# A change to a kernel

A Trainium2 kernel in raw Bass. Each change is traced through the code before it is run; then its result is given, and at the end why.

## The inputs

From the reference program:

~~~python
D_MODEL = 1024
BATCH = 1
SEQ = 256
DEPTH = 2
MEM_LEN = 256
HEAD_DIM = 64
MIX_WIDTH = 2 * D_MODEL
SSD_WIDTH = MIX_WIDTH // 2
RWKV_WIDTH = MIX_WIDTH - SSD_WIDTH
SSD_HEADS = SSD_WIDTH // HEAD_DIM
SSD_GROUPS = 2
SSD_STATE = 128
SSD_CONV = 4
SSD_CHUNK = 128
SSD_XBC = SSD_WIDTH + 2 * SSD_GROUPS * SSD_STATE
SSD_IN = SSD_WIDTH + SSD_XBC + SSD_HEADS
RWKV_HEADS = RWKV_WIDTH // HEAD_DIM
RWKV_DECAY_LORA = 64
RWKV_ICLR_LORA = 64
RWKV_GATE_LORA = 128
RWKV_IN = 3 * RWKV_WIDTH + RWKV_DECAY_LORA + RWKV_ICLR_LORA + RWKV_GATE_LORA
EVEN_IN = SSD_IN + RWKV_IN
MOBA_HEADS = D_MODEL // HEAD_DIM
MOBA_BLOCK = 256
MOBA_TOPK = 3
MOBA_QBLOCK = 128
XATTN_HEADS = 4
XATTN_HEAD_DIM = D_MODEL // XATTN_HEADS
FFN_RAW = -(-8 * D_MODEL // 3)
FFN_HIDDEN = -(-FFN_RAW // 256) * 256
N_EVEN = (DEPTH + 1) // 2
N_ODD = DEPTH // 2
DEEPNORM_ALPHA = (2 * DEPTH) ** 0.25
DEEPNORM_BETA = (8 * DEPTH) ** -0.25
LN_EPS = 1e-5
RMS_EPS = 1e-5
RWKV_LNX_EPS = 64e-5
GRID_W = 64
def setup_inputs(seed=0):
    out = dict(first_inputs(seed))
    for name, value in second_inputs(seed + 1).items():
        if name != "x":
            out[name + "_2"] = value
    return out
def setup_inputs(seed=0):
    import zlib
    import numpy as np
    out = dict(_drawn_inputs(seed))
    spreads = {}
    factors = {'ada_b_2': 3.432,
     'norm_mix_2': 6.793,
     'norm_ffn_2': 6.605,
     'conv_b1_2': 8.0,
     'conv_dw_b_2': 8.0,
     'conv_norm_2': 8.0}
    for name, (base, spread) in spreads.items():
        noise = np.random.default_rng([zlib.crc32(name.encode()), seed]).standard_normal(out[name].shape)
        drawn = base * np.exp(spread * noise) if base else spread * noise
        out[name] = jnp.asarray(drawn.astype(out[name].dtype))
    for name, factor in factors.items():
        out[name] = (out[name] * factor).astype(out[name].dtype)
    return out
~~~

## The kernel

This version passes the check below. Parts that the changes do not touch are left out, as marked.

~~~python
import math
from contextlib import ExitStack, contextmanager
import numpy as np
import concourse.bass as bass
from concourse import mybir
F32 = mybir.dt.float32
F32R = mybir.dt.float32r
ACT = mybir.ActivationFunctionType
ALU = mybir.AluOpType
AX = mybir.AxisListType
P = 128
D = 1024
DT = D // P
T = 256
C = 128
NC = T // C
HD = 64
NH = D // HD
XBC_T = 12
RW_T = 26
FFN_T = 22
SLOT = 16 * P
RING = 4
PIECE = 8 * P
PIECES = 2
ALPHA = 4.0 ** 0.25
EPS5, EPS6, LNX_EPS = 1e-5, 1e-6, 64e-5
KAPPA = math.exp(-0.5)
CONV_W = 31
PAD = CONV_W // 2
NEG = -1e30
VECTORS = [
# ... lines 33 to 42 left out
NVEC = _o
CONSTS = ["ident", "ones", "ones_model", "ones_half", "head_sum", "head_mean", "upper_strict", "upper",
          "low0"] + [f"lev{k}" for k in range(7)] + ["swap", "cond_sum"]
COFF = {n: i * P for i, n in enumerate(CONSTS)}
# ... lines 47 to 60 left out
def attention_masks():
    q = np.arange(P)[:, None, None] + P * np.arange(2)[None, :, None]
    k = np.arange(T)[None, None, :]
    return np.where(k <= q, 0.0, NEG).astype(np.float32).reshape(P, 2 * T)
# ... lines 65 to 69 left out
    def tiles(a):
        return a.reshape(-1, P, T).transpose(1, 0, 2).reshape(P, -1)
    dist = np.concatenate([tiles(fwd), tiles(bwd), tiles(seen_f), tiles(seen_b)], axis=1)
# ... lines 73 to 80 left out
    return dist.astype(np.float32), np.concatenate(order, axis=1).astype(np.float32)
class Tok:
    def __init__(self, clock, n, loop):
        self.clock, self.n, self.loop = clock, n, loop
class Count:
    def __init__(self, sem, inc=1):
        self.sem, self.inc, self.n, self.loop = sem, inc, 0, None
    def mark(self, ins):
        ins.then_inc(self.sem, self.inc)
        self.n += self.inc
        return Tok(self, self.n, self.loop)
    def here(self):
        return Tok(self, self.n, self.loop)
    def value(self, n):
        return Tok(self, n, self.loop)
class Matrix:
    def __init__(self, name, slabs, kt=8, mo=2, row0=0):
        self.name, self.slabs, self.kt, self.mo, self.row0 = name, slabs, kt, mo, row0
        self.size = kt * mo * P
        self.half = (kt * mo + 1) // 2
    def words(self, part):
        return (0, self.half * P) if part == 0 else (self.half * P, self.size)
class Loop:
    def __init__(self, index, count, per):
        self.index, self.count, self.per, self.open = index, count, per, True
SIDE = 12
M_IN_Z, M_IN_XBC, M_IN_RW = Matrix("w_in", 4), Matrix("w_in", 6, row0=4), Matrix("w_in", 13, row0=10)
M_ADA = Matrix("w_ada", 48)
M_MIX0 = Matrix("w_mix0", 8, 16, 1)
M_KV, M_XQ, M_XO = ([Matrix(f"{w}{l}", n) for l in range(2)] for w, n in (("w_kv", 8), ("w_xq", 4), ("w_xo", 4)))
M_W13 = [Matrix(f"w13_{l}", 22) for l in range(2)]
M_W2 = [Matrix(f"w2_{l}", 16, 11, 1) for l in range(2)]
M_Q, M_K, M_V = (Matrix("w_qkv", 4, row0=4 * i) for i in range(3))
M_AOUT = Matrix("w_aout", 4)
# ... lines 115 to 117 left out
M_RQ, M_RK, M_RV, M_RG = (Matrix("w_ret", n, row0=r) for n, r in ((4, 0), (4, 4), (8, 8), (8, 16)))
M_ROUT = Matrix("w_rout", 8, 16, 1)
M_GU1, M_DOWN1 = Matrix("gu_1", 22), Matrix("down_1", 16, 11, 1)
class Build:
# ... lines 122 to 134 left out
    def sem(self, name):
        return self.ctx.enter_context(self.nc.semaphore(name))
    def wait(self, e, *toks):
        for t in toks:
            if t is None:
                continue
            if isinstance(t, (list, tuple)):
                self.wait(e, *t)
                continue
            key = (e, t.clock)
            lp = t.loop
            if lp is not None and not lp.open:
                t, lp = Tok(t.clock, t.n + (lp.count - 1) * lp.per.get(t.clock, 0), None), None
            if lp is None:
                if t.n <= 0 or self.seen.get((key, None), 0) >= t.n:
                    continue
                self.seen[(key, None)] = t.n
                self.eng[e].wait_ge(t.clock.sem, t.n)
            else:
                if self.seen.get((key, lp), -1 << 30) >= t.n:
                    continue
                self.seen[(key, lp)] = t.n
                per = lp.per.get(t.clock, 0)
                assert t.n >= 1, "a wait that may be negative"
                self.eng[e].wait_ge(t.clock.sem, lp.index * per + t.n if per else t.n)
    def run(self, e, fn, *a, after=(), chain=True, **kw):
        self.wait(e, *(after if isinstance(after, (list, tuple)) else (after,)))
        if chain:
            self.wait(e, self.c[e].here())
        return self.c[e].mark(fn(*a, **kw))
    def V(self, op, *a, **kw):
        return self.run("dve", OPS[op](self.nc.vector), *a, **kw)
    def G(self, op, *a, **kw):
        return self.run("pool", OPS[op](self.nc.gpsimd), *a, **kw)
    def A(self, out, in_, func, **kw):
        return self.run("act", self.nc.scalar.activation, out, in_, func, **kw)
    def mm(self, out, lhsT, rhs, start, stop):
        return self.nc.tensor.matmul(out, lhsT, rhs, start=start, stop=stop)
    def pe(self, ins):
        return self.c["pe"].mark(ins)
    def fetched(self):
        return sum(c.n for c in self.slot_full) // 16
    def before(self, e):
        c = self.c[e]
        return Tok(c, self.start[c], c.loop)
    def all(self):
        return [c.here() for c in self.c.values()] + [self.slab_out.here(), self.loads.here(), self.piece_done.here()]
    def join(self, *engines):
        for e in engines or ("pe", "act", "dve", "pool"):
            self.wait(e, *self.all())
# ... lines 185 to 199 left out
OPS = {
# ... lines 201 to 203 left out
    "reciprocal": lambda e: e.reciprocal, "scan": lambda e: e.tensor_tensor_scan,
}
def cols(ap, n):
    return ap.rearrange("p (t o) -> p t o", o=1).broadcast_to([ap.shape[0], ap.shape[1], n])
def rows(ap, t):
    return ap.rearrange("p (o n) -> p o n", o=1).broadcast_to([ap.shape[0], t, ap.shape[1]])
def tiles(ap, n):
    return ap.rearrange("p (t n) -> p t n", n=n)
def program(nc, dram, out, taps=None):
    with ExitStack() as ctx:
        _program(Build(nc, ctx), dram, out, taps or {})
def _program(b, dram, out, taps):
# ... lines 216 to 218 left out
    V, G, A, mm = b.V, b.G, b.A, b.mm
    def sb(cols_, stack=keep, name="t", dt=F32):
        names[0] += 1
        return stack.enter_context(nc.sbuf_tensor(f"{name}_{names[0]}", [P, cols_], dt))
    class Split:
        def __init__(self, words, stack, name="x"):
            self.hi, self.lo = sb(words, stack, name + "_hi", F32R), sb(words, stack, name + "_lo", F32R)
        def __getitem__(self, sl):
            return self.hi[:, sl], self.lo[:, sl]
        def set(self, src, lo=0, after=()):
            w = src.shape[-1]
            t = A(self.hi[:, lo:lo + w], src, ACT.Copy, after=after, chain=False)
            return V("tensor_tensor", self.lo[:, lo:lo + w], src, self.hi[:, lo:lo + w].bitcast(F32),
                     ALU.subtract, after=[t], chain=False)
    vec = sb(NVEC, name="vectors")
    con = sb(P * len(CONSTS), name="constants")
    X = sb(DT * T, name="x")
# ... lines 236 to 238 left out
    psum = keep.enter_context(nc.psum_tensor("psum", [P, 8, 512], F32))
    def vv(name, lo=0, n=None):
        o, c = VOFF[name]
        return vec[:, o + lo:o + (c if n is None else lo + n)]
    def cc(name):
        return con[:, COFF[name]:COFF[name] + P]
    def load(dst, src, name=None):
        count = b.loads
        if name:
            count = Count(b.sem("load_" + name), 16)
            b.counts.append(count)
        return count.mark((nc.scalar if name else nc.sync).dma_start(dst, src))
    def tap(name, ap):
        if name in taps:
            b.wait("sp", *b.all())
            b.wait("sp", load(taps[name], ap))
            b.join()
# ... lines 256 to 258 left out
    def fetch(m, j):
        slot = b.fetched() % RING
        src = dram[m.name][m.row0 + j, :, :] if isinstance(j, int) else \
            dram[m.name][bass.ds(j + m.row0, 1), :, :].rearrange("s p n -> p (s n)")
        return b.slot_full[slot].mark(nc.sync.dma_start(ring[slot][:, 0:m.size], src))
    def round_piece(m, part):
        lo, hi = m.words(part)
        h = pieces[b.piece_hi.n % PIECES]
        return b.piece_hi.mark(nc.scalar.activation(h.hi[:, 0:hi - lo], ring[(b.fetched() - 1) % RING][:, lo:hi], ACT.Copy))
    def rest_of_piece(m, part):
        lo, hi = m.words(part)
        h = pieces[b.piece_lo.n % PIECES]
        return b.piece_lo.mark(nc.vector.tensor_tensor(
            h.lo[:, 0:hi - lo], ring[(b.fetched() - 1) % RING][:, lo:hi], h.hi[:, 0:hi - lo].bitcast(F32), ALU.subtract))
    def mm3(out, a, c, start, stop):
        for q, (l, r) in enumerate(((a[0], c[0]), (a[0], c[1]), (a[1], c[0]))):
            ins = mm(out, l, r, start and q == 0, stop and q == 2)
        return ins
    def multiply(m, x, n, part, first_bank, k0=0, start=True, stop=True):
        h = pieces[b.piece_done.n % PIECES]
        for t in range(m.half) if part == 0 else range(m.half, m.kt * m.mo):
            mt, k = t // m.kt, t % m.kt
            at_ = mt * n
            out_ = psum[:, first_bank + at_ // 512, at_ % 512:at_ % 512 + n]
            w = h[slice((t - m.half * part) * P, (t - m.half * part + 1) * P)]
            ins = mm3(out_, w, x(k + k0), start and k == 0, stop and k == m.kt - 1)
        return b.piece_done.mark(ins)
    def multiply_tokens(m, x, n, part, first_bank, **kw):
        h = pieces[b.piece_done.n % PIECES]
        for tt in range(n // P):
            out_ = psum[:, first_bank + tt // 2, (tt % 2) * 256:(tt % 2) * 256 + 256]
            for k in range(4):
                xk = tuple(a[:, tt * P:tt * P + P] for a in x(4 * part + k))
                ins = mm3(out_, xk, h[slice(k * 256, k * 256 + 256)], part == 0 and k == 0 and tt % 2 == 0,
                          part == 1 and k == 3 and tt % 2 == 1)
        return b.piece_done.mark(ins)
    def multiply_kv(m, x, n, part, first_bank, **kw):
        if part == 0:
            return multiply(m, x, n, 0, first_bank, stop=False)
        h = pieces[b.piece_done.n % PIECES]
        for tt in range(T // P):
            for k in range(DT):
                xk = tuple(a[:, tt * P:tt * P + P] for a in x(k))
                ins = mm3(psum[:, first_bank, T + tt * P:T + tt * P + P], xk, h[slice(k * P, k * P + P)],
                          False, tt == T // P - 1 and k == DT - 1)
        return b.piece_done.mark(ins)
    def multiply_conditions(part, bk):
        h = pieces[b.piece_done.n % PIECES]
        for k in range(4):
            c4 = cond4[:, 4 * (4 * part + k):4 * (4 * part + k) + 4]
            for q, w in enumerate((h.hi, h.lo)):
                ins = mm(psum[0:4, bk, 0:256], c4, w[:, k * 256:k * 256 + 256],
                         part == 0 and k == 0 and q == 0, part == 1 and k == 3 and q == 1)
        return b.piece_done.mark(ins)
    def slot_free():
        return b.piece_lo.value(2 * (b.fetched() - RING + 1))
    def piece_free():
        return b.piece_done.value(b.piece_hi.n - PIECES + 1)
    def piece_ready():
        return b.piece_lo.value(b.piece_done.n + 1)
    def leave(e, fn, *a, after=(), chain=False, **kw):
        b.wait(e, *(after if isinstance(after, (list, tuple)) else (after,)))
        if chain:
            b.wait(e, b.c[e].here())
        ins = fn(*a, **kw)
        ins.then_inc(b.slab_out.sem, b.slabs_a_result)
        b.slab_out.n += b.slabs_a_result
        return b.slab_out.here()
    b.slabs_a_result = 1
    b.prepared = None
    def prepare_first(m):
        b.wait("sp", slot_free())
        full = fetch(m, 0)
        for part in range(2):
            b.wait("act", full, piece_free())
            b.wait("dve", round_piece(m, part))
            rest_of_piece(m, part)
        b.prepared = m
    def linear(m, x, n, evac, then=None, product=multiply, halves=1, mid=None):
        nb = max(1, (m.mo * n + 511) // 512)
        depth = (4 if halves == 1 else 2) // nb
        base = b.slab_out.n
        b.wait("pe", b.slab_out.here())
        b.slabs_a_result = halves
        if b.prepared is None:
# ... lines 344 to 381 left out
    def at(ap, j, width):
        return ap[:, bass.ds(j * width, width)]
    def bank(i, lo=0, n=512):
        return psum[:, i, lo:lo + n]
    def mean_over(src, n, matrix, nt, group, b0=4):
        outs = []
        for gidx in range(nt // group):
            off = gidx * n
            o = psum[:, b0 + off // 512, off % 512:off % 512 + n]
            for k in range(group):
                t = gidx * group + k
                ins = mm(o, cc(matrix), src[:, t * n:t * n + n], k == 0, k == group - 1)
            outs.append(o)
        return b.pe(ins), outs
    def rsqrt(dst, src, eps, tmp, after=()):
        V("tensor_scalar", tmp, src, eps, None, ALU.add, after=after)
        t = A(tmp, tmp, ACT.Sqrt, after=[b.c["dve"].here()])
        return V("reciprocal", dst, tmp, after=[t])
# ... lines 400 to 404 left out
    EPS_COL = {EPS5: eps_cols[:, 0:1], EPS6: eps_cols[:, 1:2]}
# ... lines 406 to 450 left out
    def layer_norm(gain, shift, layer, split=None, meanwhile=None):
        return norm(X, X, T, EPS5, lambda k: vv(gain, 8 * layer + k, 1), lambda k: vv(shift, 8 * layer + k, 1), split, centre=True, meanwhile=meanwhile)
    def residual_linear(m, x, then, halves=1):
        b.join()
        width = m.mo * T
        def evac(j, ap, tok):
            xs = at(X, j, width)
            leave("dve", nc.vector.scalar_tensor_tensor, xs, xs, ALPHA, ap, ALU.mult, ALU.add, after=[tok])
        linear(m, x, T, evac, then, halves=halves)
        b.join()
    def copy_out(dst, width=512, e="act"):
        def evac(j, ap, tok):
            if e == "act":
                leave("act", nc.scalar.activation, at(dst, j, width), ap, ACT.Copy, after=[tok])
            else:
                leave("dve", nc.vector.tensor_copy, at(dst, j, width), ap, after=[tok])
        return evac
    def copy_tokens(dst, nt, total):
        def evac(j, ap, tok):
            d = dst.rearrange("p (t c) -> p t c", c=total)[:, :, bass.ds(j * 256, 256)]
            leave("act", nc.scalar.activation, d, ap.rearrange("p (t c) -> p t c", c=256), ACT.Copy, after=[tok])
        return evac
    def feature(x, n, lo=0, width=None, ready=None):
        def operand(k):
            if ready:
                b.wait("pe", ready[k * len(ready) // DT])
            return x[slice(k * n + lo, k * n + lo + (width or n))]
        return operand
    def softmax_rows(S, n_rows, width, scale, mx, sm, after):
        V("tensor_reduce", mx, S, AX.X, ALU.max, after=after)
        t = V("tensor_scalar", mx, mx, -scale, None, ALU.mult)
        for r in range(n_rows):
            t2 = A(S[:, r, :], S[:, r, :], ACT.Exp, bias=mx[:, r:r + 1], scale=scale,
                   accum_out=sm[:, r:r + 1], after=[t], chain=False)
        V("reciprocal", sm, sm, after=[t2])
        return V("tensor_tensor", S, S, cols(sm, width), ALU.mult)
# ... lines 487 to 492 left out
                def evac(j, ap, tok):
                    ph = b.piece_done.n // 2 % 2
                    gt, pr = gate[:, ph * n:ph * n + n], prod[:, ph * n:ph * n + n]
                    t = A(gt, ap[:, 0:n], ACT.Silu, chain=False,
                          after=[tok, Tok(b.slab_out, b.slab_out.n - 1, b.slab_out.loop)])
                    t = leave("dve", nc.vector.tensor_tensor, pr, gt, ap[:, n:2 * n], ALU.mult, after=[t])
                    t = A(at(h.hi, j, n), pr, ACT.Copy, after=[t], chain=False)
                    V("tensor_tensor", at(h.lo, j, n), pr, at(h.hi, j, n).bitcast(F32), ALU.subtract,
                      after=[t], chain=False)
# ... lines 502 to 507 left out
    def ev_ada(j, ap, tok):
        bk = 7
        ph = b.piece_done.n // 2 % 2
        row = ada_rows[0:4, ph * 256:ph * 256 + 256]
        t = A(row, ap[0:4, :], ACT.Copy, after=[tok], chain=False)
        b.wait("pe", t)
        for m in range(2):
            ins = mm(bank(bk, 256 + 2 * m, 2), row[:, m * P:m * P + P], sel, True, True)
        bias = cols(vv("ada_b")[:, bass.ds(j * 2, 2)], 2)
        leave("dve", nc.vector.tensor_tensor, tiles(at(mods, j, 4), 2), tiles(bank(bk, 256, 4), 2), bias,
              ALU.add, after=[b.pe(ins)])
    FB = ExitStack()
    with ExitStack() as L0:
# ... lines 521 to 529 left out
        with ExitStack() as S1:
            Z = sb(DT * T, S1, "z")
            XBC = sb(XBC_T * (T + 3), S1, "xbc")
            XC = sb(XBC_T * T, S1, "xc")
            RW = S1.enter_context(ExitStack())
# ... lines 535 to 549 left out
            def ev_z(j, ap, tok):
                leave("act", nc.scalar.activation, at(Z, j, 512), ap, ACT.Silu, after=[tok])
            def padded(dst, pad):
                def evac(j, ap, tok):
                    d = tiles(dst[:, :], T + pad)[:, bass.ds(j * 2, 2), pad:T + pad]
                    leave("act", nc.scalar.activation, d, tiles(ap, T), ACT.Copy, after=[tok])
                return evac
# ... lines 557 to 564 left out
            def ev_rw(j, ap, tok):
# ... lines 566 to 574 left out
                for w in range(4):
# ... lines 576 to 578 left out
                    else:
                        V("scalar_tensor_tensor", o, src, wk, o, ALU.mult, ALU.add)
            b.wait("dve", b.slab_out.here())
            b.wait("pool", zero)
            linear(M_IN_RW, feature(xs_, T), T, ev_rw, mid={"pool": 3, "dve": 4})
# ... lines 584 to 588 left out
            XD_ = sb(2 * D, S1, "x_dt")
# ... lines 590 to 594 left out
            def log1p_exp_neg_abs(x, w1, w2, w3):
                V("tensor_scalar", w1, x, -1.0, None, ALU.mult)
                V("tensor_tensor", w1, w1, x, ALU.min)
                t = A(w1, w1, ACT.Exp, after=[b.c["dve"].here()])
                t = V("tensor_scalar", w2, w1, 1.0, None, ALU.add, after=[t])
                t = A(w3, w2, ACT.Ln, after=[t])
                V("tensor_scalar", w2, w2, -1.0, 1e-30, ALU.add, ALU.max, after=[t])
                V("reciprocal", w2, w2)
                V("tensor_tensor", w2, w2, w1, ALU.mult)
                return V("tensor_tensor", w3, w3, w2, ALU.mult, after=[t])
# ... lines 605 to 615 left out
            YD = mix[:, :]
            V("tensor_tensor", tiles(YD, T), tiles(XC[:, 0:DT * T], T), cols(vv("ssd_d"), T), ALU.mult)
            b.join()
            AE, EA = tmp[:, 0:16 * C], XBC[:, 0:16 * C]
            SEG = sb(16 * C, S1, "seg")
            XDT, XDD = XD_[:, 0:D], tmp[:, 16 * C:16 * C + D]
# ... lines 622 to 690 left out
            rsd = sb(4 * T, S1, "rstd")
# ... lines 692 to 698 left out
        with ExitStack() as S2:
# ... lines 700 to 702 left out
            SG, CS, KK, BV = (sb(N8, S2, n) for n in ("sig_w", "cum", "kk", "b_vec"))
# ... lines 704 to 707 left out
            SQ, AK = sb(N8, scratch, "squares"), sb(N8, scratch, "a_scaled")
# ... lines 709 to 727 left out
            t_ak = G("tensor_tensor", tiles(AK[:, :], T), tiles(AK[:, :], T), cols(vv("k_a"), T), ALU.mult)
            b.wait("pe", t_sg, t_sq)
            t_n, _ = mean_over(SQ[:, :], T, "head_sum", DT, 1, 0)
            t = V("memset", on[:, :], 1.0)
# ... lines 732 to 750 left out
            PB = S2.enter_context(ExitStack())
# ... lines 752 to 769 left out
            def pair_steps(i, w):
# ... lines 771 to 777 left out
                DE = w.DE[:, :]
# ... lines 779 to 807 left out
                for q, src in enumerate((VP[:, 0:C], VP[:, C:T], KB[:, 0:C], KB[:, T:T + C])):
                    ins = nc.tensor.transpose(bank(w.bank_tr, q * P, P), src, cc("ident"))
                t_tr = b.pe(ins)
                for e in range(2):
                    p_ = slice(64 * e, 64 * e + 64)
                    for c in range(NC):
                        ins = mm(bank(1 + e, c * 256, 256), KB[p_, c * C:c * C + C], AR[p_, c * 256:c * 256 + 256], True, True)
                t_gk = b.pe(ins)
                V("tensor_tensor", t4, gb4[:, :, 0, :], rows(cc("lev0"), 4), ALU.mult, after=[t_m], chain=False)
                V("tensor_tensor", x4, x4, rows(cc("ident"), 4), ALU.add, chain=False, after=[t_i1])
                t_x = V("tensor_tensor", t4, t4, rows(cc("ident"), 4), ALU.add)
                t_tb = A(TR[:, :], bank(w.bank_tr), ACT.Copy, after=[t_tr], chain=False)
                t_t = t_gkm = V("tensor_tensor", tiles(GK[:, :], 256), two(1), rows(up2, 4), ALU.mult, after=[t_gk], chain=False)
                grams_out[0] = t_gkm
                yield
                for lev in range(1, 7):
# ... lines 824 to 827 left out
                    t_p = b.pe(ins)
                    t_c = A(T1[:, :], bank(L0_), ACT.Copy, after=[t_p], chain=False)
                    if lev < 6:
                        t_l = G("tensor_tensor", tiles(ML[:, ((lev + 1) % 2) * 4 * C:((lev + 1) % 2 + 1) * 4 * C], C),
                                gb4[:, :, 0, :], rows(cc(f"lev{lev + 1}"), 4), ALU.mult, after=[t_p], chain=False)
                    yield
                    b.wait("pe", t_c)
# ... lines 835 to 845 left out
                for c in range(NC):
# ... lines 847 to 851 left out
                    for e in range(2):
                        ins = mm(bank(L0_, e * 64, 64), gk4[:, 2 * e + c, 0, :], v_c[:, e * 64:e * 64 + 64], c == 0, e == 1 or c == 0)
                    t = A(R0, bank(L0_, 0, P), ACT.Copy, after=[b.pe(ins)], chain=False)
                    for e in range(2):
                        mm(bank(by, e * P, P), v_c, gk4[:, 2 * e + c, 1, :], e == 0, False)
# ... lines 857 to 862 left out
                    for e in range(2):
                        ins = mm(bank(L0_, 128 + e * 64, 64), XT[:, (2 * e + c) * C:(2 * e + c) * C + C],
                                 R0[:, e * 64:e * 64 + 64], True, True)
                    t = A(SA, bank(L0_, 128, P), ACT.Copy, after=[b.pe(ins)], chain=False)
                    yield
                    b.wait("pe", t)
                    if c == 0:
                        ins = mm(bank(L2_, 0, P), TR[:, 384:512], SA, False, True)
                        t_s = V("scalar_tensor_tensor", ST, bank(L2_, 0, P), fac[:, bass.ds(i * 2 + w.p, 1)], cc("head_sum"),
                                ALU.mult, ALU.mult, after=[b.pe(ins)], chain=False)
                    for e in range(2):
                        ins = mm(bank(by, e * P, P), SA, gb4[:, 2 * e + c, 1, :], False, e == 1)
                    t_y = b.pe(ins)
                    for e in range(2):
                        p_ = slice(64 * e, 64 * e + 64)
                        V("tensor_scalar", CS[p_, bass.ds(i * (2 * T) + (w.p * T + c * C), C)], psum[p_, by, e * P:e * P + P], 1.0, None,
                          ALU.mult, after=[t_y], chain=False)
                    yield
            def side_steps(i):
                for u in range(SIDE):
# ... lines 883 to 888 left out
                    yield
                    b.wait("pe", b.slab_out.here())
                    for part in range(2):
                        b.wait("pe", piece_ready())
# ... lines 893 to 897 left out
            per.update({c: 16 * SIDE // RING for c in b.slot_full})
            with b.loop(DT // 2, per) as i:
                streams = [side_steps(i), pair_steps(i, pairs[0]), pair_steps(i, pairs[1])]
                next(streams[1])
                while streams:
                    for st in list(streams):
                        if next(st, 1) == 1:
                            streams.remove(st)
            tap("ywkv", CS[:, :])
            Y = CS[:, :]
            b.join()
            PB.close()
            ms = Split(16 * T, S2, "mixed")
            eight = psum[:, 0:4, :].rearrange("p b n -> p (b n)")
            t_m, _ = mean_over(Y, T, "head_mean", DT, 1, 0)
            V("tensor_tensor", KK[:, :], Rr, Kr, ALU.mult)
            t_rk = V("tensor_tensor", tiles(KK[:, :], T), tiles(KK[:, :], T), cols(vv("r_k"), T), ALU.mult)
            t = V("tensor_tensor", Y, Y, eight, ALU.subtract, after=[t_m])
            t_sq = A(SG[:, :], Y, ACT.Square, after=[t])
            b.wait("pe", t_rk)
            t_b, _ = mean_over(KK, T, "head_sum", DT, 1, 4)
            b.wait("pe", t_sq)
            t_v, _ = mean_over(SG, T, "head_mean", DT, 1, 0)
            t = A(BV[:, :], eight, ACT.Ln, bias=eps_cols[:, 4:5], after=[t_v])
            t_r = A(BV[:, :], BV[:, :], ACT.Exp, scale=-0.5)
            V("tensor_tensor", KK[:, :], Vr, psum[:, 4:8, :].rearrange("p b n -> p (b n)"), ALU.mult, after=[t_b])
            b.wait("pe", t)
# ... lines 925 to 928 left out
            V("tensor_tensor", Y, Y, BV[:, :], ALU.mult, after=[t_r])
            t = b.c["dve"].here()
            for k in range(DT):
                yk = Y[:, k * T:k * T + T]
                if k % 2:
                    t_a = A(yk, yk, ACT.Identity, scale=vv("lnx_g", k, 1), bias=vv("lnx_b", k, 1), after=[t], chain=False)
                else:
                    V("tensor_scalar", yk, yk, vv("lnx_g", k, 1), vv("lnx_b", k, 1), ALU.mult, ALU.add, after=[t], chain=False)
            V("tensor_tensor", Y, Y, KK[:, :], ALU.add, after=[t_a])
            t = V("tensor_tensor", Y, Y, eight, ALU.mult, after=[t_g])
            tap("yrwkv", Y)
            ms.set(Y, DT * T, after=[t])
            residual_linear(M_MIX0, feature(ms, T), M_KV[0])
# ... lines 942 to 946 left out
    def ev_kv(j, ap, tok):
        A(at(Kall, j, T), ap[:, 0:T], ACT.Copy, after=[tok], chain=False)
        d = tiles(Vall[:, :], D)[:, :, bass.ds(j * P, P)]
        leave("act", nc.scalar.activation, d, tiles(ap[:, T:2 * T], P), ACT.Copy)
    def after_mix(layer, after_=None):
        with ExitStack() as s:
            Q, O, xs_ = sb(DT * T, s, "q"), Split(DT * T, s, "o"), Split(DT * T, s)
            ready = layer_norm("mix_g", "mix_b", layer, xs_,
                               meanwhile=None if layer else lambda: Mx.set(Kall[:, :], after=[raw_mem]))
            tap(f"mix{layer}", X[:, :])
            b.join()
            linear(M_KV[layer], feature(Mx, T), T, ev_kv, M_XQ[layer], product=multiply_kv, mid={"act": 1})
            linear(M_XQ[layer], feature(xs_, T), T, copy_out(Q), M_XO[layer])
            b.join()
            S = sb(8 * T, s, "probs")
            PT = sb(8 * T, s, "probs_t")
# ... lines 963 to 969 left out
            t = b.pe(ins)
            t = A(S[:, :], psum[:, 0:4, :].rearrange("p b n -> p (b n)"), ACT.Copy, after=[t])
            t = softmax_rows(tiles(S[:, :], T), 8, T, 256 ** -0.5, st[:, 0:8], st[:, 8:16], [t])
            b.wait("pe", t)
            for h in range(4):
                for qt in range(2):
                    for kt in range(2):
                        ins = nc.tensor.transpose(bank(4 + h, kt * T + qt * P, P),
                                                  S[:, (2 * h + qt) * T + kt * P:(2 * h + qt) * T + kt * P + P], cc("ident"))
            t = A(PT[:, :], psum[:, 4:8, :].rearrange("p b n -> p (b n)"), ACT.Copy, after=[b.pe(ins)])
            b.wait("pe", t)
            for k in range(DT):
# ... lines 982 to 986 left out
            residual_linear(M_XO[layer], feature(O, T), M_W13[layer])
        with ExitStack() as s:
            xs_ = Split(DT * T, s)
            ready = layer_norm("xa_g", "xa_b", layer, xs_)
            tap(f"xa{layer}", X[:, :])
            ffn([M_W13[layer]], xs_, T, [M_W2[layer]],
                lambda w2, h, then: residual_linear(w2, feature(h, T), then, halves=2), (M_Q, M_C1)[layer], ready)
        layer_norm("ffn_g", "ffn_b", layer, after_)
        b.join()
        tap(f"ffn{layer}", X[:, :])
    L1 = ExitStack()
    xs_ = Split(DT * T, L1)
    after_mix(0, xs_)
    with L1 as s:
        Q, K, O = (sb(DT * T, s, n) for n in ("q", "k", "o"))
# ... lines 1002 to 1010 left out
        S, PT = sb(8 * T, s, "probs"), sb(8 * T, s, "probs_t")
        st = sb(16, s, "stats")
        b.wait("dve", tm)
        S3 = S[:, :].rearrange("p (h q k) -> p h q k", h=4, q=2)
        with b.loop(4, {b.c["pe"]: 3, b.c["act"]: 12, b.c["dve"]: 10}) as i:
            t1 = A(Qs[:, :], at(Q, i, 2 * T), ACT.Copy, chain=False, after=[b.before("pe")])
            t2 = A(tiles(Vs[:, :], 256), tiles(Vt[:, :], D)[:, :, bass.ds(i * 256, 256)], ACT.Copy, chain=False)
            t3 = V("tensor_copy", Ks[:, :], at(K, i, 2 * T), after=[b.before("pe")], chain=False)
            b.wait("pe", t1, t2, t3, b.before("dve"))
            for h in range(4):
                p_ = slice(64 * (h % 2), 64 * (h % 2) + 64)
                for qt in range(2):
                    ins = mm(bank(h, qt * T, T), Qs[p_, (h // 2) * T + qt * P:(h // 2) * T + qt * P + P],
                             Ks[p_, (h // 2) * T:(h // 2) * T + T], True, True)
            t = b.pe(ins)
            for h in range(4):
                t = V("tensor_tensor", S[:, h * 2 * T:(h + 1) * 2 * T], bank(h), am[:, :], ALU.add, after=[t, t2], chain=False)
            t = softmax_rows(tiles(S[:, :], T), 8, T, HD ** -0.5, st[:, 0:8], st[:, 8:16], [t])
            b.wait("pe", t)
            for h in range(4):
                for qt in range(2):
                    for kt in range(2):
                        ins = nc.tensor.transpose(bank(4 + h, kt * T + qt * P, P),
                                                  S[:, (2 * h + qt) * T + kt * P:(2 * h + qt) * T + kt * P + P], cc("ident"))
            t = A(PT[:, :], psum[:, 4:8, :].rearrange("p b n -> p (b n)"), ACT.Copy, after=[b.pe(ins)], chain=False)
            b.wait("pe", t)
            for h in range(4):
# ... lines 1038 to 1042 left out
            for hh in range(2):
                p_ = slice(64 * hh, 64 * hh + 64)
                src = psum[p_, 0:4, 0:T].rearrange("p (a e) n -> p a e n", e=2)[:, :, hh, :]
                if hh == 0:
                    t_o = V("tensor_copy", Oi[p_, :, :], src, after=[t], chain=False)
                else:
                    A(Oi[p_, :, :], src, ACT.Copy, after=[t, t_o], chain=False)
        b.join()
        xs_.set(O[:, :])
# ... lines 1052 to 1054 left out
    R = sb(DT * 2 * T, name="streams")
# ... lines 1056 to 1062 left out
    def mod(layer, part, lo=0, n=16):
        o = layer * 96 + part * 16 + lo
        return mods[:, o:o + n]
    def modulate(src, dst, ns, layer, gain, part, work=None):
        with ExitStack() as s:
            gm = sb(16, s, "gain")
            b.join()
            V("tensor_scalar", gm[:, :], mod(layer, part + 1), 1.0, None, ALU.add)
            t = V("tensor_tensor", tiles(gm[:, :], 2), tiles(gm[:, :], 2), cols(vv(gain, 8 * layer, 8), 2), ALU.mult)
            col = (lambda k: k) if ns == 2 else (lambda k: 2 * k + 1)
            return norm(src, None, ns * T, EPS6, lambda k: gm[:, col(k):col(k) + 1], lambda k: mod(layer, part, col(k), 1),
                 dst, work=work)
    def gated_linear(m, x, then, layer, part):
        b.join()
        width, mo = m.mo * 2 * T, m.mo
        with ExitStack() as s:
            tmp = sb(4 * width, s)
            def evac(j, ap, tok):
                tm = tmp[:, 0:width]
                gates = mods[:, bass.ds(layer * 96 + part * 16 + j * (2 * mo), 2 * mo)]
                t = V("tensor_tensor", tiles(tm, T), tiles(ap, T), cols(gates, T), ALU.mult,
                      after=[tok, b.slab_out.here()], chain=False)
                leave("dve", nc.vector.tensor_tensor, at(R, j, width), at(R, j, width), tm, ALU.add, after=[t])
            linear(m, x, 2 * T, evac, then, mid={"dve": 1})
            b.join()
    with ExitStack() as s:
        W2 = 2 * T
        PW = T + 2 * PAD
        hm = Split(DT * W2, s, "modulated")
        YP = sb(DT * 2 * PW, s, "glu_padded")
# ... lines 1093 to 1098 left out
        def ev_glu(j, ap, tok):
            ph = (b.piece_done.n // 2 - 1) % 4
            gt = sg[:, ph * W2:ph * W2 + W2]
            n = b.slab_out.n
            t = A(gt, ap[:, W2:2 * W2], ACT.Sigmoid, bias=vec[:, bass.ds(j + (ob + 8), 1)], chain=False,
                  after=[tok, Tok(b.slab_out, n - 3, b.slab_out.loop)])
            leave("dve", nc.vector.scalar_tensor_tensor, yp3[:, bass.ds(j * 2, 2), PAD:PAD + T],
                  tiles(ap[:, 0:W2], T), vec[:, bass.ds(j + ob, 1)], tiles(gt, T), ALU.add, ALU.mult, after=[t])
# ... lines 1107 to 1110 left out
        PE_N = DT - PE_0
        diag = [sb(PE_N * P, s, "diagonals") for _ in range(2)]
        prod = sb(W2, s, "tap_product")
        def taps_of(k, first, last, old):
# ... lines 1115 to 1118 left out
            for q in range(PE_N):
                t = V("tensor_scalar", d[:, q * P:q * P + P], cc("ident"), w_(PE_0 + q), None, ALU.mult,
                      after=[old], chain=False)
            b.wait("pe", t)
# ... lines 1123 to 1126 left out
            for t in range(DVE_N):
# ... lines 1128 to 1130 left out
                else:
                    V("scalar_tensor_tensor", a_t, src(t), w_(t), a_t, ALU.mult, ALU.add, chain=False)
            b.dw_sum = b.c["dve"].here()
            t = DVE_N
            a_t = tiles(at(acc, t, W2), T)
# ... lines 1136 to 1144 left out
        n_loop = (CONV_W - 3) // 2
        with b.loop(n_loop, {b.c["dve"]: 2 * (PE_N + DVE_N), b.c["pe"]: 2, b.c["pool"]: 4}) as i:
            for u in range(2):
                b.dw_sum = b.c["dve"].here()
                taps_of(i * 2 + (2 + u), False, False, b.c["pe"].value(b.c["pe"].n - 1))
        for k in range(2 + 2 * n_loop, CONV_W):
# ... lines 1151 to 1156 left out
        b.join()
        tap("dwconv", acc[:, :])
        ready = norm(acc, acc, W2, EPS6, lambda k: vv("conv_norm", k // 2, 1), lambda k: 0.0, hm, centre=True, func=ACT.Silu)
        gated_linear(M_C2, feature(hm, W2, ready=ready), M_GU0[0], 0, 2)
    tap("convout", R[:, :])
    with ExitStack() as s:
        hm = Split(DT * 2 * T, s, "modulated")
        ready = modulate(R[:, :], hm, 2, 0, "norm_ffn", 3)
        ffn(M_GU0, hm, 2 * T, M_DOWN0,
            lambda w2, h, then: gated_linear(w2, feature(h, 2 * T), then, 0, 5), M_RQ, ready)
    tap("l0out", R[:, :])
    def gated_x(m, x, then, layer, part, halves=1):
        b.join()
        def evac(j, ap, tok):
            gate = mods[:, bass.ds(j * 2 + (layer * 96 + part * 16 + 1), 1)]
            leave("dve", nc.vector.scalar_tensor_tensor, at(X, j, T), ap, gate, at(X, j, T), ALU.mult, ALU.add, after=[tok])
        linear(m, x, T, evac, then, halves=halves)
        b.join()
    with ExitStack() as s:
        V("tensor_copy", tiles(X[:, :], T), r4[:, :, 1, :])
        QX, KX = sb(DT * T, s, "q"), sb(DT * 2 * T, s, "k")
        Vt = sb(4 * 2048, s, "v_tok")
        Gt, O = sb(16 * T, s, "gate"), sb(16 * T, s, "o")
        with ExitStack() as s2:
            hm = Split(DT * 2 * T, s2, "modulated")
            modulate(R[:, :], hm, 2, 1, "norm_mix", 0, work=(O, QX))
            b.join()
            xs = feature(hm, 2 * T, T, T)
            def ev_g(j, ap, tok):
                leave("act", nc.scalar.activation, at(Gt, j, 512), ap, ACT.Silu, after=[tok])
            linear(M_RQ, xs, T, copy_out(QX), M_RK)
            linear(M_RK, feature(hm, 2 * T), 2 * T, copy_out(KX, 1024), M_RV)
            linear(M_RV, feature(hm, 2 * T), 2 * T, copy_tokens(Vt[:, :], 4, 2048), M_RG, product=multiply_tokens)
            linear(M_RG, xs, T, ev_g, M_ROUT)
            b.join()
        with ExitStack() as s2:
            dist, rope = sb(12 * T, s2, "dist"), sb(4 * T, s2, "rope")
            t = load(rope[:, :], dram["rope"], "rope")
            t_dist = load(dist[:, :], dram["dist"], "dist")
            b.wait("dve", t)
            tmp = O[:, 0:DT * T]
            tab = rope[:, :].rearrange("p (w m n) -> p w m n", w=2, m=2)
            kx4 = KX[:, :].rearrange("p (h m s n) -> p h m s n", m=2, s=2, n=T)
            for dst, src, width in ((QX[:, :].rearrange("p (h m n) -> p h m n", m=2, n=T), QX, T),
                                    (kx4[:, :, :, 1, :], KX, 2 * T)):
                for k in range(DT):
                    ins = mm(bank(k // 2, (k % 2) * T, T), cc("swap"), src[:, k * width + width - T:(k + 1) * width], True, True)
                t = b.pe(ins)
                tp = tmp.rearrange("p (h m n) -> p h m n", m=2, n=T)
                tb = lambda w: tab[:, w:w + 1, :, :].broadcast_to([P, 4, 2, T])
                V("tensor_tensor", tp, psum[:, 0:4, :].rearrange("p b (m n) -> p b m n", m=2), tb(1), ALU.mult, after=[t])
                V("tensor_tensor", dst, dst, tb(0), ALU.mult)
                V("tensor_tensor", dst, dst, tp, ALU.add)
                b.join()
            dw = sb(5 * 8, s2)
            w_ = [dw[:, i * 8:i * 8 + 8] for i in range(5)]
            log1p_exp_neg_abs(vv("decay"), w_[0], w_[1], w_[2])
            V("tensor_scalar", w_[3], vv("decay"), 0.0, None, ALU.min)
            lg = w_[3]
            t_lg = V("tensor_tensor", lg, lg, w_[2], ALU.subtract)
            WF, WB, SW = sb(4 * T, s2, "w_fwd"), sb(4 * T, s2, "w_bwd"), sb(4 * T, s2, "weights")
            b.wait("act", t_dist)
            b.wait("dve", t_dist)
            for h in range(4):
                t = A(WF[:, :], dist[:, 0:4 * T], ACT.Exp, scale=lg[:, h:h + 1], after=[b.c["dve"].here()])
                t2 = A(WB[:, :], dist[:, 4 * T:8 * T], ACT.Exp, scale=lg[:, 4 + h:5 + h])
                for st_ in range(4):
                    for dd in range(2):
                        k = 2 * h + dd
                        ins = mm(bank(st_ // 2, (st_ % 2) * T, T), KX[:, k * 512 + st_ * P:k * 512 + st_ * P + P],
                                 QX[:, k * T:k * T + T], dd == 0, dd == 1)
                tq = b.pe(ins)
                V("tensor_tensor", WF[:, 2 * T:], WF[:, 2 * T:], dist[:, 8 * T:10 * T], ALU.mult, after=[t])
                V("tensor_tensor", WB[:, 2 * T:], WB[:, 2 * T:], dist[:, 10 * T:12 * T], ALU.mult, after=[t2])
                V("tensor_tensor", WF[:, :], WF[:, :], WB[:, :], ALU.add)
                t = V("scalar_tensor_tensor", SW[:, :], psum[:, 0:2, :].rearrange("p b n -> p (b n)"), 256 ** -0.5, WF[:, :],
                      ALU.mult, ALU.mult, after=[tq])
                b.wait("pe", t)
                for m in range(4):
                    for st_ in range(4):
                        ins = mm(bank(2 + m // 2, (m % 2) * T, T), Vt[:, st_ * 2048 + h * 512 + m * P:st_ * 2048 + h * 512 + m * P + P],
                                 SW[:, st_ * T:st_ * T + T], st_ == 0, st_ == 3)
                A(O[:, h * 4 * T:(h + 1) * 4 * T], psum[:, 2:4, :].rearrange("p b n -> p (b n)"), ACT.Copy, after=[b.pe(ins)])
                b.join()
        tap("reto", O[:, :])
        with ExitStack() as s2:
            sq, rs = sb(16 * T, s2), sb(8 * T, s2)
            t = A(sq[:, :], O[:, :], ACT.Square)
            b.wait("pe", t)
            t, _ = mean_over(sq, T, "ones_half", 16, 4, 4)
            rsqrt(rs[:, 4 * T:], psum[:, 4:6, :].rearrange("p b n -> p (b n)"), EPS6, rs[:, 0:4 * T], after=[t])
            for h in range(4):
                v = tiles(O[:, h * 4 * T:(h + 1) * 4 * T], T)
                V("tensor_tensor", v, v, rows(rs[:, (4 + h) * T:(5 + h) * T], 4), ALU.mult)
            V("tensor_tensor", O[:, :], O[:, :], Gt[:, :], ALU.mult)
            b.join()
        os_ = Split(16 * T, s, "o")
        os_.set(O[:, :])
        gated_x(M_ROUT, feature(os_, T), M_GU1, 1, 2)
    tap("mods", mods[:, :])
    tap("retout", X[:, :])
    with ExitStack() as s:
        hm = Split(DT * T, s, "modulated")
        ready = modulate(X[:, :], hm, 1, 1, "norm_ffn", 3)
        ffn([M_GU1], hm, T, [M_DOWN1], lambda w2, h, then: gated_x(w2, feature(h, T), then, 1, 5, halves=2), None, ready)
    b.wait("sp", *b.all())
    done = load(out, X[:, :], "out")
    b.wait("sp", done)
def slabs(w, kt, groups, by_k=False):
    t = w.reshape(-1, P, w.shape[1] // P, P)
    out = []
    for g in groups:
        for lo in range(0, t.shape[0], kt):
            order = (1, 0, 2, 3) if by_k else (1, 2, 0, 3)
            out.append(t[lo:lo + kt][:, :, list(g), :].transpose(order).reshape(P, -1))
    return np.ascontiguousarray(np.stack(out))
def arrange(inp):
    def feat(x):
        return np.ascontiguousarray(x.T.reshape(DT, P, -1).transpose(1, 0, 2).reshape(P, -1))
    def col(v):
        return np.asarray(v).reshape(-1, P).T
    two = lambda n, o=0: [(o + 2 * i, o + 2 * i + 1) for i in range(n)]
    one = lambda n: [(i,) for i in range(n)]
    pair = lambda n: [(i, n + i) for i in range(n)]
    d = {"x": feat(inp["x"][0]), "mem": feat(inp["mem"][0]), "ctx": feat(inp["ctx_2"][0])}
    w = inp["even_w_in"][0]
    main = np.concatenate([w[:, :2560], w[:, 2576:]], axis=1)
    d["w_in"] = slabs(main, 8, two(23))
    d["w_dt"] = np.ascontiguousarray(w[:, 2560:2576].reshape(DT, P, 16).transpose(1, 0, 2).reshape(P, -1))
    d["w2a2"], d["g2"] = np.concatenate([inp["rwkv_w2"][0], inp["rwkv_a2"][0]], axis=0), inp["rwkv_g2"][0]
    d["w_mix0"] = slabs(inp["even_w_out"][0], 16, one(8))
    kv = inp["xa_wkv"]
    for l in range(2):
        d[f"w_kv{l}"] = slabs(kv[l], 8, pair(8))
    d["w_ada"] = np.concatenate([slabs(inp["ada_w_2"][l], 8, two(24), True) for l in range(2)])
    for l in range(2):
        d[f"w_xq{l}"] = slabs(inp["xa_wq"][l], 8, two(4))
        d[f"w_xo{l}"] = slabs(inp["xa_wo"][l], 8, two(4))
        d[f"w13_{l}"] = slabs(inp["ffn_w13"][l], 8, pair(FFN_T))
        d[f"w2_{l}"] = slabs(inp["ffn_w2"][l], 11, one(8))
# ... lines 1297 to 1329 left out
    d["causal"] = attention_masks()
    d["dist"], d["rope"] = retention_constants()
    return {k: np.ascontiguousarray(a, dtype=np.float32) if a.dtype == np.float32 else a for k, a in d.items()}
def build(nc, arrays, tap_shapes=None):
    dram = {n: nc.dram_tensor(f"in_{n}", a.shape, F32, kind="ExternalInput").ap() for n, a in arrays.items()}
    out = nc.dram_tensor("out", (P, DT * T), F32, kind="ExternalOutput").ap()
    taps = {n: nc.dram_tensor(f"tap_{n}", s, F32, kind="ExternalOutput").ap() for n, s in (tap_shapes or {}).items()}
    program(nc, dram, out, taps)
def kernel(**inputs):
    import concourse.bacc as _bacc
    from concourse.bass_utils import run_bass_kernel_spmd as _run
    arrays = arrange({k: np.asarray(v) for k, v in inputs.items()})
    nc = _bacc.Bacc("TRN2", target_bir_lowering=False, num_devices=1)
    build(nc, arrays)
    r = _run(nc, [{f"in_{n}": a for n, a in arrays.items()}], core_ids=[0])
    y = r.results[0]["out"]
    return y.reshape(P, DT, T).transpose(1, 0, 2).reshape(D, T).T.reshape(1, T, D)
~~~

## The check

Each version is built for the chip and then run in the instruction-level simulator with its race detector on. The run must end, and the outputs must be finite and agree with the reference within bounds. A version can fail by a data race, a semaphore race, a deadlock, NaN or inf, wrong values, a read of memory that it has not written, or a refusal by the build. The simulator fills memory that was never written with NaN and refuses most reads of bytes that still belong to an earlier tile.

## Change 1, to the kernel above

~~~diff
--- before.py
+++ after.py
@@ -1217,38 +1217,47 @@
             WF, WB, SW = sb(4 * T, s2, "w_fwd"), sb(4 * T, s2, "w_bwd"), sb(4 * T, s2, "weights")
             b.wait("act", t_dist)
             b.wait("dve", t_dist)
+            rs = sb(2 * T, s2, "rstd")
+            def sum_squares(h, t_sq):
+                b.wait("pe", t_sq)
+                for k in range(4):
+                    ins = mm(bank(4 + h % 2, 0, T), cc("ones_half"), R[:, (4 * h + k) * T:(4 * h + k + 1) * T], k == 0, k == 3)
+                return b.pe(ins)
+            def scale_head(h, t_ss):
+                t = A(rs[:, 0:T], bank(4 + h % 2, 0, T), ACT.Sqrt, bias=EPS_COL[EPS6], after=[t_ss])
+                V("reciprocal", rs[:, T:2 * T], rs[:, 0:T], after=[t])
+                oh = slice(h * 4 * T, (h + 1) * 4 * T)
+                V("tensor_tensor", tiles(O[:, oh], T), tiles(O[:, oh], T), rows(rs[:, T:2 * T], 4), ALU.mult)
+                V("tensor_tensor", O[:, oh], O[:, oh], Gt[:, oh], ALU.mult)
+            t_sw = t_o = t_sq = None
             for h in range(4):
-                t = A(WF[:, :], dist[:, 0:4 * T], ACT.Exp, scale=lg[:, h:h + 1], after=[b.c["dve"].here()])
-                t2 = A(WB[:, :], dist[:, 4 * T:8 * T], ACT.Exp, scale=lg[:, 4 + h:5 + h])
+                t = A(WF[:, :], dist[:, 0:4 * T], ACT.Exp, scale=lg[:, h:h + 1], after=[t_lg, t_sw])
+                t2 = A(WB[:, :], dist[:, 4 * T:8 * T], ACT.Exp, scale=lg[:, 4 + h:5 + h], chain=False)
+                b.wait("pe", t_sw)
                 for st_ in range(4):
                     for dd in range(2):
                         k = 2 * h + dd
                         ins = mm(bank(st_ // 2, (st_ % 2) * T, T), KX[:, k * 512 + st_ * P:k * 512 + st_ * P + P],
                                  QX[:, k * T:k * T + T], dd == 0, dd == 1)
                 tq = b.pe(ins)
+                t_ss = sum_squares(h - 1, t_sq) if h else None
                 V("tensor_tensor", WF[:, 2 * T:], WF[:, 2 * T:], dist[:, 8 * T:10 * T], ALU.mult, after=[t])
                 V("tensor_tensor", WB[:, 2 * T:], WB[:, 2 * T:], dist[:, 10 * T:12 * T], ALU.mult, after=[t2])
                 V("tensor_tensor", WF[:, :], WF[:, :], WB[:, :], ALU.add)
-                t = V("scalar_tensor_tensor", SW[:, :], psum[:, 0:2, :].rearrange("p b n -> p (b n)"), 256 ** -0.5, WF[:, :],
-                      ALU.mult, ALU.mult, after=[tq])
-                b.wait("pe", t)
+                t_sw = V("scalar_tensor_tensor", SW[:, :], psum[:, 0:2, :].rearrange("p b n -> p (b n)"), 256 ** -0.5, WF[:, :],
+                         ALU.mult, ALU.mult, after=[tq])
+                b.wait("pe", t_sw, t_o)
                 for m in range(4):
                     for st_ in range(4):
                         ins = mm(bank(2 + m // 2, (m % 2) * T, T), Vt[:, st_ * 2048 + h * 512 + m * P:st_ * 2048 + h * 512 + m * P + P],
                                  SW[:, st_ * T:st_ * T + T], st_ == 0, st_ == 3)
-                A(O[:, h * 4 * T:(h + 1) * 4 * T], psum[:, 2:4, :].rearrange("p b n -> p (b n)"), ACT.Copy, after=[b.pe(ins)])
-                b.join()
-        tap("reto", O[:, :])
-        with ExitStack() as s2:
-            sq, rs = sb(16 * T, s2), sb(8 * T, s2)
-            t = A(sq[:, :], O[:, :], ACT.Square)
-            b.wait("pe", t)
-            t, _ = mean_over(sq, T, "ones_half", 16, 4, 4)
-            rsqrt(rs[:, 4 * T:], psum[:, 4:6, :].rearrange("p b n -> p (b n)"), EPS6, rs[:, 0:4 * T], after=[t])
-            for h in range(4):
-                v = tiles(O[:, h * 4 * T:(h + 1) * 4 * T], T)
-                V("tensor_tensor", v, v, rows(rs[:, (4 + h) * T:(5 + h) * T], 4), ALU.mult)
-            V("tensor_tensor", O[:, :], O[:, :], Gt[:, :], ALU.mult)
+                t_pv = b.pe(ins)
+                if h:
+                    scale_head(h - 1, t_ss)
+                oh = slice(h * 4 * T, (h + 1) * 4 * T)
+                t_o = A(O[:, oh], psum[:, 2:4, :].rearrange("p b n -> p (b n)"), ACT.Copy, after=[t_pv])
+                t_sq = A(R[:, oh], O[:, oh], ACT.Square, after=[t_o])
+            scale_head(3, sum_squares(3, t_sq))
             b.join()
         os_ = Split(16 * T, s, "o")
         os_.set(O[:, :])
~~~

### Trace

1. The diff, hunk by hunk.
   - `rs = sb(2 * T, s2, "rstd")`: a new 512-word SBUF buffer, 2 KiB per partition. Columns 0:256 take the Sqrt and columns 256:512 its reciprocal.
   - `sum_squares`: four matmuls of `ones_half` against `R` into bank 4 + h%2, columns 0:256.
   - `scale_head`: an ACT Sqrt into `rs[:, 0:T]`, then three DVE instructions on `rs`, `O` and `Gt`.
   - Head loop: the Exp pair waits on `t_lg, t_sw`, and the WB Exp gets `chain=False`. PE waits on `t_sw`, `t_sq` and `t_o`. The square goes to `R[:, oh]`. The per-head `b.join()` is gone.
   - The separate normalisation block and the tap `reto` are removed; one `b.join()` stays at the end.

2. Does the space still fit? The head-loop scope holds dist 12 KiB, rope 4 KiB, `dw` 160 bytes, three weight buffers at 12 KiB, and now `rs` at 2 KiB, about 30.2 KiB. In the same parent scope, `hm = Split(DT * 2 * T, ...)` needs 2 × 4096 × 4 = 32 KiB, and later `os_` also needs 32 KiB. The peak does not rise.

3. Is `R` free for the squares? It has DT·2·T = 4096 columns, and four heads of 1024 fill it exactly. `modulate(R[:, :], hm, 2, 1, "norm_mix", 0, work=(O, QX))` is its last printed reader, with `b.join()` calls after it. Later code modulates `X`, and `gated_x` accumulates into `X`. `sum_squares(h)` reads columns (4h+k)·T, which is exactly what `A(R[:, oh], O[:, oh], ACT.Square, ...)` wrote. The bytes match.

4. Are the new operands legal? Sqrt reads PSUM and writes SBUF on ScalarE, with a [P,1] bias from `EPS_COL[EPS6]`, printed as `eps_cols[:, 1:2]`; the line that fills that column is left out. The reciprocal is SBUF to SBUF. The matmul output is 256 fp32 columns of one bank. Adding eps through the bias before the root is the same formula as the removed `rsqrt`.

5. The removed `b.join()` gave every engine a wait on every counter. To number what replaces it, let DVE stand at n after `t_lg`, ACT at a, PE at p.
   - h=0: ACT Exp a+1, Exp a+2, copy a+3, square a+4. PE scores p+1, PV p+2. DVE n+1 to n+4, so `t_sw` = n+4.
   - h=1: ACT Exp a+5, a+6, Sqrt(0) a+7, copy a+8, square a+9. PE scores p+3, sums(0) p+4, PV p+5. DVE n+5 to n+8 (`t_sw` = n+8), reciprocal(0) n+9, two multiplies n+10, n+11.
   - h=2: ACT Exp a+10, a+11, Sqrt(1) a+12. PE scores p+6, sums(1) p+7, PV p+8. DVE n+12 to n+15, reciprocal(1) n+16.

6. Are WF and WB overwritten while still read? At h=1 the Exp a+5 waits for DVE n+4, the last reader of WF; the add that read WB is n+3, chained before it. The unchained Exp a+6 follows that wait in ACT's own stream and writes a different buffer. `after=[t]` and `after=[t2]` cover the reads.

7. Banks 0 and 1: `b.wait("pe", t_sw)` precedes the next scores, so the DVE read has finished. SW: DVE rewrites it at n+8 after `tq` = p+3. The Trainium skill's TensorE page says matmuls start and complete in program order, so p+3 implies the SW reads of p+2 are over.

8. Banks 2 and 3: PV(1) waits for `t_o` = a+3, the copy out. Banks 4 and 5: sums(2) rewrites bank 4 at h=3 after `b.wait("pe", t_sq)` for square(2), which ACT's chained stream places after Sqrt(0) at a+7. PSUM reuse is ordered.

9. `O`: DVE scales head 0 at n+10, chained behind reciprocal n+9, which waits for a+7. ACT's copy a+3 and square a+4 are chained before a+7. The next copy writes another head's columns. `Gt` was written before earlier joins.

10. `rs[:, T:2T]` is written and read by DVE alone, with `chain=True`, so its reuse is ordered.

11. `rs[:, 0:T]` crosses engines and there is only one copy. Read after write is held by `V("reciprocal", rs[:, T:2 * T], rs[:, 0:T], after=[t])`. What holds the next write after that read? Sqrt(1), a+12, is `A(rs[:, 0:T], bank(4 + h % 2, 0, T), ACT.Sqrt, ..., after=[t_ss])`: it waits for PE p+7 and, through the chain, ACT a+11.

12. Do those waits imply reciprocal(0), DVE n+9? ACT's latest DVE wait is at Exp a+10, `t_sw` = n+8, one short. On the PE side, p+6 came after `b.wait("pe", t_sw)` with n+8, and p+7 after `t_sq` = a+9. PE's wait for n+15 stands after p+7 in the stream. The copy a+8 waited for p+5, itself behind n+8. No path reaches n+9.

13. Could `run` add a cross-engine wait? It issues only `after` and, for `chain`, `self.c[e].here()` of the same engine. The only join left is after the last head. So DVE's read at n+9 and ACT's write at a+12 touch the same 256 columns unordered. The architecture page of the Trainium skill has engines running in parallel, synchronised only through semaphores. The long stretch of work between the two makes them far apart in time, but no semaphore orders them.

14. The other trips: Sqrt(2) at h=3 waits on ACT's side for DVE n+15, while reciprocal(1) is n+16: the same gap. Sqrt(3) after the loop waits for sums(3), and PE's newest DVE wait is `t_sw` of h=3, while reciprocal(2) comes one after it. Alternating the PSUM bank does not double `rs`.

15. Is there a cycle of waits? Each token belongs to an instruction already emitted, so no engine waits for something placed later; deadlock is excluded. `None` tokens are skipped by `if t is None`.

16. Weighing: space, operands, PSUM, `O`, `R`, SW and the weights all close. The single-buffered Sqrt half of `rs` does not, on three successive head pairs. The missing order belongs to the program, not one schedule, so a happens-before race detector should report a write-after-read race at head 1's Sqrt. The values would probably be right, since the reciprocal is normally long finished.

Verdict before the run: it fails with a data race (chance of passing: 7 in 100).

### Result

The version failed with a data race.

~~~text
RaceCondition: Single-core race (core 0)
WRITE(rstd_174) without proper synchronization with prior op READ(rstd_174) which is DVE instruction #1688, but this WRITE is only synchronized with DVE instructions through #1687.
Prior Instruction I-17359 : DVE Reciprocal wait:S[done_dve]>=953 out=[dt.float32@rstd_174_set+256:[[512, 128], [1, 256]]] in=[dt.float32@rstd_174_set:[[512, 128], [1, 256]]]  update:S[done_dve]++1
Current Instruction I-17416 : ACT Activation wait:S[done_act]>=647 out=[dt.float32@rstd_174_set:[[512, 128], [1, 256]]] in=[dt.float32@psum_set+2560:[[4096, 128], [1, 256]], dt.float32@eps_13_set+1:[[5, 128], [1, 1]], 1, 0] func=ActivationFunctionType.Sqrt  update:S[done_act]++1
~~~

## Trying a fix

Steps 11 to 13 found this: prior `I-17359` (DVE #1688) is reciprocal(0), n+9; current `I-17416`, reading `psum_set+2560` (bank 5), is Sqrt(1), synchronized only through #1687, n+8. Each later Sqrt needs the previous reciprocal's token; a returned token serves all of step 14's cases.

~~~diff
--- before.py
+++ after.py
@@ -1224,11 +1224,12 @@
                     ins = mm(bank(4 + h % 2, 0, T), cc("ones_half"), R[:, (4 * h + k) * T:(4 * h + k + 1) * T], k == 0, k == 3)
                 return b.pe(ins)
-            def scale_head(h, t_ss):
-                t = A(rs[:, 0:T], bank(4 + h % 2, 0, T), ACT.Sqrt, bias=EPS_COL[EPS6], after=[t_ss])
-                V("reciprocal", rs[:, T:2 * T], rs[:, 0:T], after=[t])
+            def scale_head(h, t_ss, t_rs):
+                t = A(rs[:, 0:T], bank(4 + h % 2, 0, T), ACT.Sqrt, bias=EPS_COL[EPS6], after=[t_ss, t_rs])
+                t_rs = V("reciprocal", rs[:, T:2 * T], rs[:, 0:T], after=[t])
                 oh = slice(h * 4 * T, (h + 1) * 4 * T)
                 V("tensor_tensor", tiles(O[:, oh], T), tiles(O[:, oh], T), rows(rs[:, T:2 * T], 4), ALU.mult)
                 V("tensor_tensor", O[:, oh], O[:, oh], Gt[:, oh], ALU.mult)
-            t_sw = t_o = t_sq = None
+                return t_rs
+            t_sw = t_o = t_sq = t_rs = None
             for h in range(4):
                 t = A(WF[:, :], dist[:, 0:4 * T], ACT.Exp, scale=lg[:, h:h + 1], after=[t_lg, t_sw])
@@ -1254,9 +1255,9 @@
                 t_pv = b.pe(ins)
                 if h:
-                    scale_head(h - 1, t_ss)
+                    t_rs = scale_head(h - 1, t_ss, t_rs)
                 oh = slice(h * 4 * T, (h + 1) * 4 * T)
                 t_o = A(O[:, oh], psum[:, 2:4, :].rearrange("p b n -> p (b n)"), ACT.Copy, after=[t_pv])
                 t_sq = A(R[:, oh], O[:, oh], ACT.Square, after=[t_o])
-            scale_head(3, sum_squares(3, t_sq))
+            scale_head(3, sum_squares(3, t_sq), t_rs)
             b.join()
         os_ = Split(16 * T, s, "o")
~~~

Sqrt(1), Sqrt(2) and Sqrt(3) now wait for the reciprocal that read `rs[:, 0:T]` before them; Sqrt(0) gets `None`, which `wait` skips. The tokens belong to instructions already emitted, so no cycle of waits arises, and no buffer or increment is added. The remaining risk is a second fault, in the reuse of `R`, `O` or a PSUM bank, or in the values, that the first race hid; the recount finds none. Chance of passing: 91 in 100.

The patched version passed the check.

The pass confirms the repair: the detector accepts the version with all head pairs ordered, though the version was not run on a chip. The patch cures the fault and adds only the missing order: `t_rs` reaches the next Sqrt and undoes nothing of the change. It gives up the chance that a Sqrt overlaps the previous reciprocal, which one copy of `rs[:, 0:T]` does not allow.

## Why change 1 failed

The rule is from the code: `run` adds only the `after` tokens and a same-engine chain, so a read on DVE holds back a later write on ACT only through a token that reaches ACT. Before the change the normalisation ran once, after the loop, so its scratch was not reused from head to head, and `b.join()` closed each head.

On a chip the hazard is real, by the architecture page that step 13 cites. Wrong values look unlikely: at least a copy and a square run on ACT between two Sqrts, while the reciprocal waits only for the first Sqrt and earlier DVE work (not run).

The trace in hindsight. The verdict before the run was right, and by the real cause. Steps 11 and 12 decided it, and step 13 excluded a wait from elsewhere. The first sentence of step 5 says too much: by default `join` makes PE, ACT, DVE and Pool wait, not SP, and only on the counters that `all` lists; the count that follows does not rest on it. The printed semaphore values fit the count of step 5 as well: `done_dve` 953 as n+8 and `done_act` 647 as a+11.

Step 4 left open who fills `eps_cols[:, 1:2]`, a left-out line; the pass of the patched version suggests that it is filled, not where. That version also passes with the space, PSUM, `O` and `R` reuse of steps 2 to 9 unchanged. The later pairs of step 14 take the same kind of token in the repair. Step 16's remark that values would probably be right is a judgement that no run tested.

To carry over. When a per-iteration join is removed and a single scratch buffer is written by one engine and read by another, find the token that makes the next write wait for the last read, directly or through another engine's waits; alternating the PSUM bank does not protect the SBUF scratch.
